# A change to a kernel

A Trainium2 kernel in raw Bass. Each change is traced through the code before it is run; then its result is given, and at the end why.

## The inputs

From the reference program:

~~~python
D_MODEL = 1024
BATCH = 1
SEQ = 512
DEPTH = 2
DEC_BATCH = 8
DEC_SEQ = 4
PAST_LEN = 1024
PAGE_SIZE = 128
W_CONV = D_MODEL // 4
W_POOL = D_MODEL // 4
W_ATTN = D_MODEL - W_CONV - W_POOL
N_HEADS = 8
HEAD_DIM = W_ATTN // N_HEADS
CONV_WIDTH = 3
POOL_WINDOWS = (2, 4, 8, 16)
POOL_GROUP = W_POOL // len(POOL_WINDOWS)
POOL_PREV = max(POOL_WINDOWS) - 1
IDX_HEADS = 8
IDX_DIM = 64
TOPK_MAX = 256
NUM_BUCKETS = 32
MAX_DISTANCE = 128
D_FF = ((8 * D_MODEL // 3 + 127) // 128) * 128
Q_BLOCK = 128
EPS = 1e-6
SPLITS = (W_CONV, W_CONV, W_CONV, W_POOL, W_ATTN, W_ATTN, W_ATTN, IDX_HEADS * IDX_DIM, IDX_DIM, IDX_HEADS)
D_IN = sum(SPLITS)
kernel_name = "hymba_conv_pool_dsa_macaron_step"
_drawn_inputs = setup_inputs
def setup_inputs(seed: int = 0) -> dict:
    key = jax.random.key(seed)
    ks = jax.random.split(key, 32)
    n_pages = PAST_LEN // PAGE_SIZE
    n_used = DEC_BATCH * n_pages
    n_phys = n_used + max(1, n_used // 4)
    f32 = jnp.float32
    def nrm(k, shape, scale=1.0):
        return jax.random.normal(k, shape, f32) * scale
    def gain(k, shape):
        return 1.0 + 0.01 * jax.random.normal(k, shape, f32)
    page_table = jax.random.permutation(ks[7], n_phys)[:n_used].reshape(DEC_BATCH, n_pages).astype(jnp.int32)
    return {
        'x_prompt': nrm(ks[0], (BATCH, SEQ, D_MODEL)),
        'x_sample': nrm(ks[1], (DEC_BATCH, DEC_SEQ, D_MODEL)),
        'cache_k': nrm(ks[2], (DEPTH, n_phys, PAGE_SIZE, N_HEADS, HEAD_DIM)),
        'cache_v': nrm(ks[3], (DEPTH, n_phys, PAGE_SIZE, N_HEADS, HEAD_DIM)),
        'cache_kidx': nrm(ks[4], (DEPTH, n_phys, PAGE_SIZE, IDX_DIM)),
        'state_conv': nrm(ks[5], (DEPTH, DEC_BATCH, CONV_WIDTH - 1, W_CONV)),
        'state_pool': nrm(ks[6], (DEPTH, DEC_BATCH, POOL_PREV, W_POOL)),
        'page_table': page_table,
        'norm_ffn1': gain(ks[8], (DEPTH, D_MODEL)),
        'ffn1_gate': nrm(ks[9], (DEPTH, D_MODEL, D_FF), D_MODEL ** -0.5),
        'ffn1_up': nrm(ks[10], (DEPTH, D_MODEL, D_FF), D_MODEL ** -0.5),
        'ffn1_down': nrm(ks[11], (DEPTH, D_FF, D_MODEL), D_FF ** -0.5),
        'norm_mix': gain(ks[12], (DEPTH, D_MODEL)),
        'w_in': nrm(ks[13], (DEPTH, D_MODEL, D_IN), D_MODEL ** -0.5),
        'conv_w': nrm(ks[14], (DEPTH, CONV_WIDTH, W_CONV), 0.5),
        'pool_w': nrm(ks[15], (DEPTH, len(POOL_WINDOWS), POOL_GROUP, POOL_GROUP), POOL_GROUP ** -0.5),
        'pool_scale': gain(ks[16], (DEPTH, W_POOL)),
        'w_o': nrm(ks[17], (DEPTH, D_MODEL, D_MODEL), D_MODEL ** -0.5),
        'norm_ffn2': gain(ks[18], (DEPTH, D_MODEL)),
        'ffn2_gate': nrm(ks[19], (DEPTH, D_MODEL, D_FF), D_MODEL ** -0.5),
        'ffn2_up': nrm(ks[20], (DEPTH, D_MODEL, D_FF), D_MODEL ** -0.5),
        'ffn2_down': nrm(ks[21], (DEPTH, D_FF, D_MODEL), D_FF ** -0.5),
        'rel_bias': nrm(ks[22], (NUM_BUCKETS, N_HEADS), 0.5),
        'norm_final': gain(ks[23], (D_MODEL,)),
    }
def setup_inputs(seed=0):
    import zlib
    import numpy as np
    out = dict(_drawn_inputs(seed))
    spreads = {}
    factors = {'norm_ffn1': 4.194,
     'norm_mix': 2.67,
     'pool_scale': 8.0,
     'norm_ffn2': 8.0,
     'norm_final': 5.796}
    for name, (base, spread) in spreads.items():
        noise = np.random.default_rng([zlib.crc32(name.encode()), seed]).standard_normal(out[name].shape)
        drawn = base * np.exp(spread * noise) if base else spread * noise
        out[name] = __import__('jax').numpy.asarray(drawn.astype(out[name].dtype))
    for name, factor in factors.items():
        out[name] = (out[name] * factor).astype(out[name].dtype)
    return out
~~~

## The kernel

This version passes the check below. Parts that the changes do not touch are left out, as marked.

~~~python
from contextlib import ExitStack
import numpy as np
import concourse.bass as bass
from concourse import mybir
F32 = mybir.dt.float32
F32R = mybir.dt.float32r
I32 = mybir.dt.int32
ACT = mybir.ActivationFunctionType
ALU = mybir.AluOpType
ds = bass.ds
P = 128
D, SEQ, DEPTH, DB, DT, PAST, PAGE = 1024, 512, 2, 8, 4, 1024, 128
DFF, NH, HD, IH, ID = 2816, 8, 64, 8, 64
WC, WP, WA = 256, 256, 512
NPG = PAST // PAGE
TOK = SEQ + DB * DT
HT = TOK // 2
KC = D // P
FB = DFF // 256
# ... lines 20 to 29 left out
RAW_SLOTS, SPLIT_SLOTS = 3, 6
# ... lines 31 to 37 left out
NTD, NTP = LS + DT - 1, SEQ + P - 1
# ... lines 39 to 47 left out
    pb, ph, pt = p // 32, p % 32 // 4, p % 4
# ... lines 49 to 65 left out
def bucket_one_hots():
    dist = np.concatenate([PAST + DT - 1 - np.arange(NTD), SEQ - 1 - np.arange(NTP)])
    n = np.maximum(dist, 0)
    nf = np.maximum(n, 1).astype(np.float32)
    large = 16 + (np.log(nf / 16) / np.float32(np.log(8.0)) * 16).astype(np.int32)
    b = np.where(n < 16, n, np.minimum(large, 31))
# ... lines 72 to 82 stand in the diff
V_AT = {1: 0, 3: 1, 5: 2, 7: 3, 10: 4, 12: 5, 14: 6, 16: 7}
MIX += ['PL0']
for _n in range(18):
    MIX += [f'PL{_n + 1}'] * (_n < 15) + [f'PT{_n - 1}'] * (1 <= _n < 17) + [f'PO{_n - 2}'] * (_n >= 2) + ['SO0'] * (_n == 8)
MIX += ['SO1']
MIX += [f'WO{n}' for n in range(8)]
MIX_NO = {n: i for i, n in enumerate(MIX)}
assert len(MIX_NO) == len(MIX)
# ... lines 91 to 102 left out
def trunk(nc, a):
    ctx = ExitStack()
    with ctx:
        sem_n = [0]
        def sem(name):
            sem_n[0] += 1
            return ctx.enter_context(nc.semaphore(name))
# ... lines 110 to 116 left out
        def at(name, shape, offset, dt=F32):
            return nc.alloc_sbuf_tensor_at(name, shape, dt, offset=offset)
        r_x, r_hhi, r_hlo = region(KC * TOK * 4), region(KC * TOK * 4), region(KC * TOK * 4)
        xT = at("xT", [P, KC, TOK], r_x)
        h_hi = at("h_hi", [P, KC, TOK], r_hhi, F32R)
        h_lo = at("h_lo", [P, KC, TOK], r_hlo, F32R)
        yT = at("yT", [P, KC, TOK], r_hlo)
        kpages0 = at("kpages0", [P, NPG, WA], r_hhi)
        keysT = at("keysT", [P, 4, LS], r_hlo)
        strip = at("strip", [P, NH, SEQ], r_hhi)
        r_cat = region(KC * TOK * 4)
        cat = at("cat", [P, KC, TOK], r_cat)
        act_hi = at("act_hi", [P, 2, TOK], r_cat, F32R)
        act_lo = at("act_lo", [P, 2, TOK], r_cat + 2 * TOK * 4, F32R)
        srelu = at("srelu", [P, 2, 3, LT], r_cat + 4 * TOK * 4)
        sq = at("sq", [P, 3, TOK], r_cat + 4 * TOK * 4)
        yst = at("yst", [P, 2, D], r_cat)
# ... lines 134 to 142 stand in the diff
        lg = at("lg", [P, 2, LS], r_raw)
        r_whi, r_wlo = region(SPLIT_SLOTS * 4096), region(SPLIT_SLOTS * 4096)
        w_hi = at("w_hi", [P, SPLIT_SLOTS, 1024], r_whi, F32R)
        w_lo = at("w_lo", [P, SPLIT_SLOTS, 1024], r_wlo, F32R)
        kpages = [kpages0, at("kpages1", [P, NPG, WA], r_wlo)]
        vpages = [at("vpages0", [P, NPG, WA], r_whi), at("vpages1", [P, NPG, WA], r_wlo), at("vpages2", [P, NPG, WA], r_hlo)]
        oh = at("oh", [32, NTD + NTP], r_whi)
        r_qk, r_q, r_cz = region(4 * TOK * 4), region(4 * TOK * 4), region(4 * TOK * 4)
        qi = at("qi", [P, 4, TOK], r_qk)
        kT = at("kT", [P, 4, TOK], r_qk)
        qT = at("qT", [P, 4, TOK], r_q)
        kipages = at("kipages", [P, DB, NPG, ID], r_q)
        cz = at("cz", [P, 4, TOK], r_cz)
# ... lines 156 to 161 stand in the diff
        ki = at("ki", [P, TOK], region(TOK * 4))
        wi = at("wi", [P, TOK], region(TOK * 4))
        NUX = 2 + SEQ + DB * 6
        ucx = at("ucx", [P, NUX], region(NUX * 4))
        NPX = 15 + SEQ + DB * 19
        r_pb = region(3 * 2720)
        pb = [at(f"pb{n}", [P, NPX], r_pb + 2720 * n) for n in range(3)]
        tp_sb = at("tp_sb", [NH, NTP], r_pb + 2720)
        conv_t = [at(f"conv_t{n}", [P, NUX], r_pb + 2720 * (1 + n)) for n in range(2)]
# ... lines 171 to 174 left out
        vn = at("vn", [P, 5, WA], r_vn)
# ... lines 176 to 178 left out
        rstd = at("rstd", [P, TOK], r_pb)
        vecs = at("vecs", [P, DEPTH * 32 + 8], region((DEPTH * 32 + 8) * 4))
        lv = at("lv", [P, 32], region(128))
# ... lines 182 to 185 left out
        qis = at("qis", [ID, DB, 32], region(1024))
# ... lines 187 to 189 left out
        rel_sb = at("rel_sb", [32, NH], region(32))
        relx = at("relx", [32, DT, P], r_wlo + 4096)
        epsb = at("epsb", [P, 1], region(32))
# ... lines 193 to 201 stand in the diff
        WOFF = {1: 0, 2: 2 * P, 3: 5 * P}
        ps = ctx.enter_context(nc.psum_tensor("ps", [P, 8, 512], F32))
        pair = lambda p, rows=P, n=HT: ps[0:rows, 2 * p:2 * p + 2, 0:n]
        loaded = [sem(f"raw_loaded{r}") for r in range(RAW_SLOTS)]
        units_hi = sem("units_hi")
        units_split = sem("units_split")
        tiles = sem("tiles")
# ... lines 209 to 214 stand in the diff
        s_xrow = [sem("xrow0"), sem("xrow1")]
        zeroed, relx_done, tp_done = sem("zeroed"), sem("relx_done"), sem("tp_done")
        lv_done, st_loaded, pw_loaded, st_done = sem("lv_done"), sem("st_loaded"), sem("pw_loaded"), sem("st_done")
        z_done, wt_done, relu_done, iacc_done = sem("z_done"), sem("wt_done"), sem("relu_done"), sem("iacc_done")
        kidx_loaded = sem("kidx_loaded")
        kit_done, score_mm, srelu_done, sc_done = sem("kit_done"), sem("score_mm"), sem("srelu_done"), sem("sc_done")
        topk, masks_done = sem("topk_steps"), sem("masks_done")
        pool_chain = sem("pool_chain")
        ucx_done, d_done, qz_done = sem("ucx_done"), sem("d_done"), sem("qz_done")
        keys_padded = sem("keys_padded")
        tail_done, pm_done, kin_done, nat_done = sem("tail_done"), sem("pm_done"), sem("kin_done"), sem("nat_done")
        k_loaded = [[sem(f"k_loaded{b}_{hf}") for hf in range(2)] for b in range(2)]
        v_loaded = [sem(f"v_loaded{b}") for b in range(3)]
        keys_odd = sem("keys_odd_done")
        keys_done, logit_mm, lg_done, lgb_done = sem("keys_done"), sem("logit_mm"), sem("lg_done"), sem("lgb_done")
        slog_done, sexp_done, snorm_done = sem("slog_done"), sem("sexp_done"), sem("snorm_done")
        ptr_done, sout_mm, sout_done = sem("ptr_done"), sem("sout_mm"), sem("sout_done")
        own_done = sem("own_done")
        strip_loaded = sem("strip_loaded")
        plog_done, pexp_done, pnorm_done = sem("plog_done"), sem("pexp_done"), sem("pnorm_done")
        ppt_done, po_done = sem("ppt_done"), sem("po_done")
        cathi_done, cat_ready = sem("cathi_done"), sem("cat_ready")
        out_nat = [sem("out_nat0"), sem("out_nat1")]
        out_small, y_done = sem("out_small"), sem("y_done")
        s_y = [sem("out_y0"), sem("out_y1")]
        passed = {n: sem(f"passed_{n}") for n in ("sp", "act", "pool", "dve", "pe")}
        def hold(eng, who, s, v):
            eng.wait_ge(s, v)
            eng.sem_inc(passed[who], 1)
        def unit0(l, ph):
            return l * U_LAYER + (0, U_FFN, U_FFN + U_MIX)[ph]
# ... lines 246 to 249 left out
        def T(l, name):
            return tile0(l, 1) + MIX_NO[name] + 1
        def norm_no(l, ph):
            return l * 3 + ph
        TAIL = SEQ - 15
        NEWROWS = DB * DT
        rows_of = lambda t: P if t < 4 else NEWROWS
# ... lines 257 to 259 left out
        def _(sp):
# ... lines 261 to 283 left out
                        hold(sp, "sp", tiles, tile0(l, 0) + 1)
# ... lines 285 to 307 left out
            for t in range(5):
                if t >= 2:
                    sp.wait_ge(tiles, t - 1)
                src = (a['x_prompt'][0, t * P:(t + 1) * P, :] if t < 4
# ... lines 312 to 325 left out
            with sp.Fori(0, DEPTH) as l:
                ffn(l, 0)
                hold(sp, "sp", tiles, tile0(l, 0) + 1)
# ... lines 329 to 333 left out
                for c in range(4):
                    k0, s = 4 * (c % 2), raw[:, c % 3, 0:512].rearrange("p (k n) -> p k n", k=4)
                    if c < 2:
                        load(l, 1, 0, c, s[:, :, 0:ID], w_in[l, :, k0:k0 + 4, C_KI:C_KI + ID])
                        sp.dma_start(s[:, :, ID:2 * ID], w_in[l, :, k0:k0 + 4, C_KI:C_KI + ID]).then_inc(loaded[c % 3], 16)
                    else:
                        load(l, 1, 0, c, s, w_in[l, :, k0:k0 + 4, D_IN - P:D_IN])
                def z_unit(n):
                    f0 = first_col[Z_TILES[n][:-1]] + P * int(Z_TILES[n][-1])
                    load(l, 1, 0, n + 2, k_rows(n + 2), w_in[l, :, :, f0:f0 + P])
                for n in range(2, 6):
                    z_unit(n)
                for n in range(6, 26):
# ... lines 347 to 364 stand in the diff
                for t in range(DT):
                    sp.dma_start(a['pool_sample'].rearrange("l b t (j c) -> l b t j c", c=P)[l, :, 11 + t, :, :],
                                 tail_st[15 + t:15 + t + 4 * DB - 3:4, :, :]).then_inc(out_small, 16)
                for t in range(2):
                    sp.dma_start(a['conv_sample'].rearrange("l b t (j c) -> l b t j c", c=P)[l, :, t, :, :],
                                 conv_st[4 + t:4 + t + 6 * DB - 5:6, :, 0:P]).then_inc(out_small, 16)
                sp.dma_start(a['conv_prompt'].rearrange("l b t (j c) -> l (b t) j c", c=P)[l, :, :, :], conv_st[0:2, :, P:2 * P]).then_inc(out_small, 16)
                pages(l, 0, 0, NPG, vpages[0], cv, v_loaded[0])
                hold(sp, "sp", s_scr, 16)
                hold(sp, "sp", tiles, T(l, f'KT{DB - 2}_3'))
                for h in range(NH):
                    src = bass.AP(a['scratch'].tensor, h * P * NTP + P - 1, [[NTP - 1, P], [1, SEQ]])
                    sp.dma_start(strip[:, h, :], src).then_inc(strip_loaded, 16)
                for b in range(1, DB):
                    if b == 1:
                        hold(sp, "sp", tiles, T(l, f'KT{DB - 1}_3'))
# ... lines 381 to 385 left out
                hold(sp, "sp", tiles, T(l, 'PTN1'))
# ... lines 387 to 399 left out
        def _(act):
# ... lines 401 to 404 left out
            def hi(l, ph, i, c, n=1024, slot_free=None):
# ... lines 406 to 408 left out
                act.activation(w_hi[:, c % 6, 0:n], raw[:, c % 3, 0:n], ACT.Copy).then_inc(units_hi, 1)
            AHEAD = 3
            def squares(k, xready, early=True, ahead=None):
                for c in range(KC):
# ... lines 413 to 416 left out
                    act.activation(sq[:, slot, :], xT[:, c, :], ACT.Square).then_inc(sq_done, 1)
                    if ahead is not None and 4 <= c < 4 + AHEAD:
                        hi(ahead[0], ahead[1], 0, c - 4, ahead[2])
            def root(stats_done):
                act.wait_ge(tiles, stats_done)
                act.activation(halves(rstd[:, :]), pair(0), ACT.Sqrt, scale=1.0 / D, bias=epsb[:, 0:1]).then_inc(rt_done, 1)
# ... lines 423 to 430 stand in the diff
                root(t0 + 1)
                if f == 0:
                    hi(l, ph, 0, 0)
# ... lines 434 to 438 left out
                def act_high(i, down_done):
                    act.wait_ge(tiles, down_done)
                    for m in range(2):
                        act.wait_ge(gu_done, s0 + 2 * i + m + 1)
                        act.activation(act_hi[:, m, :], gated[:, m, :], ACT.Copy).then_inc(acthi_done, 1)
# ... lines 444 to 458 left out
            act.activation(tp_sb[:, 0:512], ps[0:NH, 4, :], ACT.Copy).then_inc(tp_done, 1)
            act.activation(tp_sb[:, 512:NTP], ps[0:NH, 5, 0:NTP - 512], ACT.Copy).then_inc(tp_done, 1)
# ... lines 461 to 463 left out
            with act.Fori(0, DEPTH) as l:
                act.wait_ge(lv_done, l + 1)
                ffn(l, 0)
                root(T(l, 'STATS'))
                act.wait_ge(tiles, T(l, 'ST'))
                act.activation(states[:, :, :], ps[:, 2:4, 0:136], ACT.Copy).then_inc(st_done, 1)
# ... lines 470 to 476 stand in the diff
                    act.wait_ge(tiles, T(l, name))
                    act.activation(halves(zdst[name]), pair((Z_NO[name] + 2) % 4), ACT.Copy).then_inc(z_done, 1)
                def hi_m(c):
                    prev = c - 6
                    name = ('KI' if prev < 2 else Z_TILES[max(prev - 2, 1)] if prev < 28 else f'WO{prev - 28}')
                    hi(l, 1, 0, c, slot_free=T(l, name))
# ... lines 483 to 491 left out
                for n in range(12):
                    L = (2 + n // 4) * P
                    act.wait_ge(tiles, T(l, f'IS{n}'))
                    if n >= 2:
                        act.wait_ge(iacc_done, l * 27 + 2 * (n - 1))
                    act.activation(prelu[:, n % 2, :, 0:L], pair(2 + n % 2, P, L), ACT.Relu, scale=ID ** -0.5).then_inc(relu_done, 1)
                hold(act, "act", wt_done, l * 6 + 6)
                for b in range(DB):
                    act.wait_ge(tiles, T(l, f'KIT{b}'))
                    if b >= 2:
                        hold(act, "act", score_mm, l * DB + b - 1)
                    act.activation(kidxT[:, b % 2, 0:PAST].rearrange("p (a b) -> p a b", a=2), pair(2 + b % 2, ID, 512), ACT.Copy).then_inc(kit_done, 1)
                    act.activation(kidxT[:, b % 2, PAST:PAST + DT], ki[0:ID, SEQ + DT * b:SEQ + DT * (b + 1)], ACT.Copy).then_inc(kit_done, 1)
                    if b == 4:
                        act.wait_ge(score_mm, l * DB + 4)
                        act.activation(srelu[:, 0, :, :], ps[:, 0:3, 0:LT], ACT.Relu, scale=ID ** -0.5).then_inc(srelu_done, 1)
                act.wait_ge(score_mm, l * DB + DB)
                act.activation(srelu[:, 1, :, :], ps[:, 0:3, 0:LT], ACT.Relu, scale=ID ** -0.5).then_inc(srelu_done, 1)
                act.wait_ge(tiles, T(l, 'SC'))
                act.activation(work_s[:, :].rearrange("p (a b) -> p a b", a=3), ps[0:32, 4:7, 0:LT], ACT.Copy).then_inc(sc_done, 1)
                def tail_and_pooled(j):
                    act.wait_ge(tiles, T(l, f'TL{j}'))
                    act.activation(tail_st[:, j, :], ps[0:47, 0, 0:P], ACT.Copy).then_inc(tail_done, 1)
                    act.activation(conv_st[:, j, 0:P], ps[0:6 * DB, 1, 0:P], ACT.Copy).then_inc(tail_done, 1)
                    act.activation(conv_st[0:2, j, P:2 * P], ps[0:2, 1, P:2 * P], ACT.Copy).then_inc(tail_done, 1)
                    act.wait_ge(tiles, T(l, f'PM{j}'))
                    act.activation(halves(cat[:, 2 + j, :]), pair(1), ACT.Copy, scale=lv[:, POOL_SC + j:POOL_SC + j + 1]).then_inc(pm_done, 1)
                z_with_hi(6, 18)
                hi_m(22)
# ... lines 521 to 544 stand in the diff
                        if j == 0 and b > 0:
                            hold(act, "act", logit_mm, l * DB + b)
                        act.activation(keysT[:, :, 256 * j:256 * j + 256], ps[:, 4:6, :].rearrange("p a (c n) -> p (a c) n", n=256),
                                       ACT.Copy).then_inc(keys_done, 1)
                    act.activation(keysT[:, :, PAST:PAST + DT], kT[:, :, SEQ + DT * b:SEQ + DT * (b + 1)], ACT.Copy).then_inc(keys_done, 1)
                    if b % 4 == 3:
                        act.wait_ge(logit_mm, l * DB + b + 1)
                        act.activation(lg[:, b // 4, :].rearrange("p (a b) -> p a b", a=3), ps[:, 0:3, 0:LT], ACT.Copy, scale=SCALE).then_inc(lg_done, 1)
# ... lines 553 to 557 left out
                for n in range(18):
# ... lines 559 to 568 left out
                    if 1 <= n < 17:
                        L = ((n - 1) // 4 + 1) * P
                        act.wait_ge(tiles, T(l, f'PT{n - 1}'))
                        if n >= 2:
                            act.wait_ge(tiles, T(l, f'PO{n - 2}'))
                        act.activation(pTp[:, :, 0:L], pair(2, P, L), ACT.Copy).then_inc(ppt_done, 1)
                    if n == 16:
                        act.wait_ge(d_done, l * 2 + 2)
                        for c in range(4):
                            act.activation(h_hi[:, c, :], cat[:, c, :], ACT.Copy).then_inc(cathi_done, 1)
# ... lines 579 to 583 left out
                for c in range(4, KC):
                    act.activation(h_hi[:, c, :], cat[:, c, :], ACT.Copy).then_inc(cathi_done, 1)
                for n in range(3, 8):
                    hi_m(28 + n)
                squares(norm_no(l, 2), x0(l, 2), ahead=(l, 2, 1024))
                ffn(l, 1)
# ... lines 590 to 596 stand in the diff
                    act.wait_ge(s_y[t % 2], 16 * (t // 2))
                b0 = 2 * (t % 4)
                act.activation(yst[0:rows_of(t), t % 2, :].rearrange("p (a b) -> p a b", a=2), ps[0:rows_of(t), b0:b0 + 2, :], ACT.Copy).then_inc(y_done, 1)
        @block.gpsimd
        def _(pool):
# ... lines 602 to 609 stand in the diff
                        lo(l, ph, j, c)
                for c in range(U_FFN - 2, U_FFN):
                    lo(l, ph, 0, c)
            pool.memset(pw[:, :, :], 0.0).then_inc(zeroed, 1)
            pool.wait_ge(tiles, T_START)
            pool.sem_inc(units_split, RAW_SLOTS)
            with pool.Fori(0, DEPTH) as l:
                ffn(l, 0)
                steps = [0]
                def link(ins):
                    steps[0] += 1
                    ins.then_inc(pool_chain, 1)
                    hold(pool, "pool", pool_chain, l * POOL_CHAIN + steps[0])
# ... lines 623 to 629 stand in the diff
                    link(pool.memset(ucx[:, 0:2], 0.0))
                    link(pool.tensor_copy(ucx_new[:, :, 0:2], new(states[:, j, 120:136], 2)))
# ... lines 632 to 664 stand in the diff
                    link(pool.tensor_tensor(m[:, 15:31], w[:, 15:31], cst[:, CO['rcnt'] + 16 * j:CO['rcnt'] + 16 * j + 16], ALU.mult))
# ... lines 666 to 682 stand in the diff
                for h in range(NH):
                    r = 64 * (h % 2)
# ... lines 685 to 699 stand in the diff
                    pool.tensor_tensor(lg[:, g, :], lg[:, g, :], bias_s[:, :], ALU.add).then_inc(lgb_done, 1)
                for c in range(28, 36):
                    lo(l, 1, 0, c)
# ... lines 703 to 705 left out
        def _(dve):
            def add_square(k, c):
# ... lines 708 to 710 left out
                dve.tensor_tensor(sq[:, 0, :], sq[:, 0, :], sq[:, 1 + c % 2, :], ALU.add).then_inc(ssum_done, 1)
            def norm(l, k):
                dve.wait_ge(rt_done, k + 1)
# ... lines 714 to 729 stand in the diff
                t0, s0, xb = tile0(l, ph), (l * 2 + f) * 2 * FB, x0(l, ph)
                norm((l, ph), norm_no(l, ph))
                def gate_up(i, tile, again):
                    for m in range(2):
# ... lines 734 to 737 left out
                        dve.tensor_tensor(halves(gated[:, m, :]), pair(2 + m), halves(silu[:, m, :]), ALU.mult).then_inc(gu_done, 1)
                def act_low(i):
                    for m in range(2):
                        dve.wait_ge(acthi_done, s0 + 2 * i + m + 1)
                        dve.tensor_tensor(act_lo[:, m, :], gated[:, m, :], act_hi[:, m, :].bitcast(F32), ALU.subtract).then_inc(act_ready, 1)
                def add_down(i, tile, last=False):
                    for c in range(KC):
                        dve.wait_ge(x_updates, xb + 8 * i)
                        dve.wait_ge(tiles, tile + c)
                        dve.scalar_tensor_tensor(halves(xT[:, c, :]), pair(c % 4), 0.5, halves(xT[:, c, :]), ALU.mult, ALU.add).then_inc(x_updates, 1)
# ... lines 748 to 778 left out
            with dve.Fori(0, DEPTH) as l:
# ... lines 780 to 788 left out
                for e in range(2):
                    for c in range(4):
                        src = (qi[0:ID, c, SEQ:TOK] if e == 0 else ps[0:ID, 1, 32 * (c + 1):32 * (c + 2)])
# ... lines 792 to 848 left out
                def s_norm(g):
# ... lines 850 to 853 left out
                    dve.tensor_scalar(lg[:, g, :], lg[:, g, :], sstat[:, g, 3:4], None, ALU.mult).then_inc(snorm_done, 1)
                    dve.wait_ge(snorm_done, n0 + 2)
                    if g == 1:
                        dve.wait_ge(tiles, T(l, 'PTN0'))
                    new_p = lg[:, g, PAST:PAST + DT].unsqueeze(1).to_broadcast([P, DB, DT])
                    dve.tensor_tensor(pnew[:, :].rearrange("p (b t) -> p b t", t=DT), new_p,
                                      C('own_batch', n=32, off=32 * g).rearrange("p (b t) -> p b t", t=DT), ALU.mult).then_inc(snorm_done, 1)
                def s_transposed(g):
                    dve.wait_ge(tiles, T(l, f'PTR{g}'))
                    dve.tensor_copy(pTs[g][:, :, :].rearrange("p (a k) n -> p a (k n)", a=2), pair((2, 0)[g], P, 512)).then_inc(ptr_done, 1)
                    dve.wait_ge(tiles, T(l, f'PTN{g}'))
                    dve.tensor_copy(pTn[g][:, :], ps[0:32, (6, 2)[g], 0:P]).then_inc(ptr_done, 1)
                def s_own(g):
                    dve.wait_ge(sout_mm, l * DB + 4 * g + 4)
                    dve.tensor_tensor(o_own[:, :].rearrange("p (h d) -> p h d", h=NH), ps[:, 7, :].rearrange("p (h d) -> p h d", h=NH),
                                      C('own_head').unsqueeze(2).to_broadcast([P, NH, HD]), ALU.mult).then_inc(own_done, 1)
# ... lines 870 to 875 stand in the diff
                s_transposed(0)
                s_norm(1)
                s_transposed(1)
                def p_logits(n):
                    qb, c = n // 4, n % 4
# ... lines 881 to 888 stand in the diff
                    dve.wait_ge(tiles, T(l, f'PL{n}'))
                    dve.scalar_tensor_tensor(probs[:, n % 2, :, 0:L], pair(n % 2, P, L), SCALE,
                                             strip[:, 2 * c:2 * c + 2, SEQ - L:SEQ], ALU.mult, ALU.add).then_inc(plog_done, 1)
                    hold(dve, "dve", plog_done, l * 64 + 4 * n + 1)
                    mask = C('causal') if qb == 0 else work_p[:, WOFF[qb]:WOFF[qb] + L]
                    for e in range(2):
                        row = probs[:, n % 2, e, 0:L]
                        dve.tensor_tensor_reduce(out=row, in0=row, in1=mask, scale=1.0, scalar=2 * NEG, op0=ALU.add, op1=ALU.max,
                                                 accum_out=stat[:, n % 2, e:e + 1]).then_inc(plog_done, 1)
                    dve.wait_ge(plog_done, l * 64 + 4 * n + 3)
                    dve.tensor_scalar(stat[:, n % 2, 2:4], stat[:, n % 2, 0:2], -1.0, None, ALU.mult).then_inc(plog_done, 1)
                def p_norm(n):
# ... lines 901 to 904 left out
                    for e in range(2):
                        row = probs[:, n % 2, e, 0:L]
                        dve.tensor_scalar(row, row, stat[:, n % 2, 6 + e:7 + e], None, ALU.mult).then_inc(pnorm_done, 1)
# ... lines 908 to 918 left out
                for c in range(KC):
                    dve.wait_ge(cathi_done, l * KC + c + 1)
                    dve.tensor_tensor(h_lo[:, c, :], cat[:, c, :], h_hi[:, c, :].bitcast(F32), ALU.subtract).then_inc(cat_ready, 1)
                for c in range(KC):
                    dve.wait_ge(tiles, T(l, f'WO{c}'))
                    dve.tensor_tensor(halves(xT[:, c, :]), pair(c % 4), halves(xT[:, c, :]), ALU.add).then_inc(x_updates, 1)
# ... lines 925 to 930 left out
        def _(pe):
            ones = C('ones')
            def split_ready(l, ph, i, c):
                pe.wait_ge(units_split, unit0(l, ph) + 6 * i + c + 1 + RAW_SLOTS)
            def product(out, w0, w1, xh, xl, first, last):
                for w, x in ((w0, xh), (w0, xl), (w1, xh)):
                    for hf in range(2):
                        ins = pe.matmul(out[:, hf, :], w, x[:, HT * hf:HT * (hf + 1)],
                                        start=first and w is w0 and x is xh, stop=last and w is w1)
                return ins
            def unit_tile(c, p, ks, wait_h=None, first=True, last=True):
# ... lines 942 to 948 stand in the diff
            def stats(k):
                pe.wait_ge(ssum_done, (k + 1) * (KC - 1))
                for hf in range(2):
                    ins = pe.matmul(pair(0)[:, hf, :], ones, sq[:, 0, HT * hf:HT * (hf + 1)], start=True, stop=True)
# ... lines 953 to 1006 left out
            with pe.Fori(0, DEPTH) as l:
# ... lines 1008 to 1020 left out
                def z(n):
                    split_ready(l, 1, 0, n + 2)
                    unit_tile(n + 2, (n + 2) % 4, range(KC)).then_inc(tiles, 1)
# ... lines 1024 to 1069 left out
                def tail(j):
# ... lines 1071 to 1073 left out
                    pe.transpose(ps[0:2, 1, P:2 * P], ucx[:, SEQ:SEQ + 2], ident).then_inc(tiles, 1)
# ... lines 1075 to 1080 left out
                for n in range(6, 18):
                    if n in (8, 9):
                        pe.wait_ge(sc_done, l + 1)
                    if n >= 10:
                        pe.wait_ge(z_done, l * 26 + n - 3)
                    z(n)
# ... lines 1087 to 1093 stand in the diff
                        pe.wait_ge(pm_done, l * 2 + 1)
# ... lines 1095 to 1101 stand in the diff
                ins.then_inc(tiles, 1)
                for t in range(5):
                    r, bank = rows_of(t), 2 * ((t + 1) % 4)
                    if t == 3:
# ... lines 1106 to 1123 stand in the diff
                        hold(pe, "pe", keys_done, l * 24 + 3 * ((m - 2) // 4) + (m - 2) % 4 // 2 + 1)
                    if j % 2 == 0:
                        hold(pe, "pe", k_loaded[b % 2][j // 2], l * 4 * 64 + (b // 2 + 1) * 64)
# ... lines 1127 to 1129 left out
                            ins = pe.transpose(ps[:, 4 + 2 * (j % 2) + c // 2, col:col + P], kpages[b % 2][:, pg, P * c:P * (c + 1)], ident)
                    ins.then_inc(tiles, 1)
                def logits(b):
# ... lines 1133 to 1138 stand in the diff
                    hold(pe, "pe", keys_odd, l * 16 + 2 * b + 2)
                    r = 32 * (b % 4)
                    for t in range(3):
# ... lines 1142 to 1249 left out
def kernel(**inputs):
# ... lines 1251 to 1262 left out
    aps['scratch'] = nc.dram_tensor("bias_by_distance", (NH, P, NTP), F32, kind="Internal").ap()
# ... lines 1264 to 1266 left out
~~~

## The check

Each version is built for the chip and then run in the instruction-level simulator with its race detector on. The run must end, and the outputs must be finite and agree with the reference within bounds. A version can fail by a data race, a semaphore race, a deadlock, NaN or inf, wrong values, a read of memory that it has not written, or a refusal by the build. The simulator fills memory that was never written with NaN and refuses most reads of bytes that still belong to an earlier tile. The race detector takes semaphore waits and drains, with what follows from them, as order. Queue order serves between TensorE's matmuls and transposes, except in the row-tile case below; on another engine it does not order a compute instruction's write after an earlier compute instruction's read, whatever the distance. It also counts as data races, when nothing orders them, two engines on one PSUM bank and 32-partition quadrant, reads included; two matmuls from different row tiles of one tiling mode into one bank and quadrant; and two Pool instructions in which different Q7 cores both read or both write the same 16 partitions, the cores being counted from each operand's start partition. A wait on an engine's compute instruction covers its earlier compute instructions. Most reads of SBUF or PSUM bytes last written under another tensor's name are refused, padding included.

## Change 1, to the kernel above

~~~diff
--- before.py
+++ after.py
@@ -72,11 +72,11 @@
     return (np.arange(32)[:, None] == b[None, :]).astype(np.float32)
 Z_TILES = ['KI', 'WI', 'QI0', 'QI1', 'QI2', 'QI3',
            'CG0', 'XIN0', 'BG0', 'U0', 'Q0', 'Q1', 'Q2', 'Q3', 'K0', 'K1', 'K2', 'K3',
-           'V0', 'V1', 'V2', 'V3', 'CG1', 'XIN1', 'BG1', 'U1']
+           'CG1', 'XIN1', 'BG1', 'U1', 'V0', 'V1', 'V2', 'V3']
 Z_NO = {n: i for i, n in enumerate(Z_TILES)}
 MIX = ['STATS', 'ST'] + Z_TILES[:6] + ['WT'] + [f'IS{n}' for n in range(12)]
-MIX += [f'KIT{b}' for b in range(DB)] + ['SC'] + Z_TILES[6:18] + ['TL0', 'PM0'] + Z_TILES[18:22]
-MIX += ['KIN'] + [f'NT{n}' for n in range(5)] + Z_TILES[22:]
+MIX += [f'KIT{b}' for b in range(DB)] + ['SC'] + Z_TILES[6:18] + ['TL0', 'PM0'] + Z_TILES[18:]
+MIX += ['KIN'] + [f'NT{n}' for n in range(5)]
 for _b in range(DB):
     MIX += [f'KT{_b}_0', f'KT{_b}_1'] + ['TL1', 'PM1'] * (_b == 4) + [f'KT{_b}_2', f'KT{_b}_3']
 MIX += ['MX0', 'MX1', 'PTR0', 'PTN0', 'PTR1', 'PTN1']
@@ -134,9 +134,9 @@
         r_sg = region(4 * TOK * 4)
         silu = at("silu", [P, 2, TOK], r_sg)
         gated = at("gated", [P, 2, TOK], r_sg + 2 * TOK * 4)
-        normed = at("normed", [P, 2, TOK], r_sg)
+        normed = at("normed", [P, 4, TOK], r_sg)
         prelu = at("prelu", [P, 2, 2, SEQ], r_sg)
-        kn_stage = at("kn_stage", [P, 2, WA], r_sg)
+        v_sb = at("v_sb", [P, 4, TOK], r_sg)
         probs = at("probs", [P, 2, 2, SEQ], r_sg)
         r_raw = region(RAW_SLOTS * 4096)
         raw = at("raw", [P, RAW_SLOTS, 1024], r_raw)
@@ -156,6 +156,8 @@
         r_ws = region(LS * 4)
         pTs = [at("pTs0", [P, NPG, P], r_whi + 16384), at("pTs1", [P, NPG, P], r_cz)]
         pTn = [at("pTn0", [32, P], r_whi + 20480), at("pTn1", [32, P], r_ws + 2048)]
+        kn_stage = at("kn_stage", [P, 4, WA], r_whi + 16384)
+        kn_last = at("kn_last", [DB * DT, WA], r_wlo + 16384)
         o_own = at("o_own", [P, WA], r_ws)
         pnew = at("pnew", [P, 32], r_whi + 20992)
         pTp = at("pTp", [P, 2, SEQ], r_cz + 4096)
@@ -193,9 +195,10 @@
         pt_sb = at("pt_sb", [1, DB * NPG], region(DB * NPG * 4), I32)
         vrows = at("vrows", [P, P], r_wlo + 8192)
         srow = at("srow", [P, 2, WC], r_vn + 4096)
-        tail_st = at("tail_st", [47, 2, P], r_sg + 5376)
-        conv_st = at("conv_st", [6 * DB, 2, 2 * P], r_sg + 6400)
-        ki_st = at("ki_st", [P, 5, ID], r_sg + 4096)
+        r_stage = r_cat + 4 * TOK * 4 + 4096
+        tail_st = at("tail_st", [47, 2, P], r_stage + 1280)
+        conv_st = at("conv_st", [6 * DB, 2, 2 * P], r_stage + 2304)
+        ki_st = at("ki_st", [P, 5, ID], r_stage)
         C = lambda name, rows=P, n=None, off=0: cst[0:rows, CO[name] + off:CO[name] + off + (n or _CW[name])]
         ident = C('ident')
         halves = lambda ap: ap.rearrange("p (a b) -> p a b", a=2)
@@ -209,6 +212,8 @@
         x_updates = sem("x_updates")
         sq_done, ssum_done, rt_done, rstd_done = sem("sq_done"), sem("ssum_done"), sem("rt_done"), sem("rstd_done")
         normed_done, hhi_done, h_ready = sem("normed_done"), sem("hhi_done"), sem("h_ready")
+        gained = sem("gained")
+        h_odd = sem("h_odd_ready")
         silu_done, gu_done = sem("silu_done"), sem("gu_done")
         acthi_done, act_ready = sem("acthi_done"), sem("act_ready")
         s_in, s_oh, s_scr = sem("start_loads"), sem("onehots_loaded"), sem("bias_scratch")
@@ -347,18 +352,19 @@
                     z_unit(n)
                 def keys(b):
                     for hf in range(2):
-                        hold(sp, "sp", tiles, T(l, f'KT{b - 2}_{2 * hf + 1}' if b >= 2 else 'U1'))
+                        hold(sp, "sp", tiles, T(l, f'KT{b - 2}_{2 * hf + 1}' if b >= 2 else 'V3'))
                         pages(l, b, 4 * hf, 4, kpages[b % 2], ck, k_loaded[b % 2][hf])
+                keys(0)
                 hold(sp, "sp", kin_done, l * 2 + 2)
                 sp.dma_start(a['kidx_prompt'].rearrange("l b (t p) d -> l p (b t) d", p=P)[l, :, :, :], ki_st[:, 0:4, :]).then_inc(out_small, 16)
                 sp.dma_start(a['kidx_sample'].rearrange("l b t d -> l (b t) d")[l, :, :], ki_st[0:NEWROWS, 4, :]).then_inc(out_small, 16)
                 for t in range(5):
                     hold(sp, "sp", nat_done, l * 10 + 2 * t + 2)
-                    for n, rows in (('k', kn_stage[0:rows_of(t), t % 2, :]), ('v', vn[0:rows_of(t), t, :])):
+                    for n, rows in (('k', kn_stage[:, t, :] if t < 4 else kn_last[:, :]), ('v', vn[0:rows_of(t), t, :])):
                         dst = (a[n + '_prompt'].rearrange("l b s h d -> l (b s) (h d)")[l, t * P:(t + 1) * P, :] if t < 4
                                else a[n + '_sample'].rearrange("l b s h d -> l (b s) (h d)")[l, :, :])
                         sp.dma_start(dst, rows).then_inc(out_nat[t % 2], 16)
-                for b in range(DB):
+                for b in range(1, DB):
                     keys(b)
                 hold(sp, "sp", tail_done, l * 6 + 6)
                 sp.dma_start(a['pool_prompt'].rearrange("l b t (j c) -> l (b t) j c", c=P)[l, :, :, :], tail_st[0:15, :, :]).then_inc(out_small, 16)
@@ -423,8 +429,11 @@
             def split_h(l, ph):
                 for c in range(KC):
                     act.wait_ge(normed_done, norm_no(l, ph) * KC + c + 1)
-                    act.activation(h_hi[:, c, :], normed[:, c % 2, :], ACT.Copy,
+                    act.activation(h_hi[:, c, :], normed[:, c % 4, :], ACT.Copy,
                                    scale=lv[:, 8 * ph + c:8 * ph + c + 1]).then_inc(hhi_done, 1)
+                    if c % 2:
+                        act.activation(normed[:, c % 4, :], normed[:, c % 4, :], ACT.Copy,
+                                       scale=lv[:, 8 * ph + c:8 * ph + c + 1]).then_inc(gained, 1)
             def ffn(l, f):
                 ph = 2 * f
                 t0, s0 = tile0(l, ph), (l * 2 + f) * 2 * FB
@@ -470,7 +479,7 @@
                 split_h(l, 1)
                 zdst = {'KI': ki[:, :], 'WI': wi[:, :]}
                 for c in range(4):
-                    zdst |= {f'QI{c}': qi[:, c, :], f'Q{c}': qT[:, c, :], f'K{c}': kT[:, c, :], f'V{c}': cz[:, c, :]}
+                    zdst |= {f'QI{c}': qi[:, c, :], f'Q{c}': qT[:, c, :], f'K{c}': kT[:, c, :], f'V{c}': v_sb[:, c, :]}
                 for j in range(2):
                     zdst |= {n + str(j): cz[:, q, :] for q, n in enumerate(('CG', 'XIN', 'BG', 'U'))}
                 def z(name):
@@ -521,24 +530,18 @@
                 hi_m(23)
                 act.wait_ge(iacc_done, l * 27 + 24)
                 tail_and_pooled(0)
-                for n in range(18, 22):
+                for n in range(18, 26):
+                    if n < 22:
+                        hi_m(n + 6)
                     z(Z_TILES[n])
-                for c in range(24, 26):
-                    hi_m(c)
                 act.wait_ge(tiles, T(l, 'KIN'))
                 act.activation(ki_st[:, 0:4, :], ps[:, 0, 0:4 * ID].rearrange("p (t d) -> p t d", d=ID), ACT.Copy).then_inc(kin_done, 1)
                 act.activation(ki_st[0:NEWROWS, 4, :], ps[0:NEWROWS, 0, 4 * ID:5 * ID], ACT.Copy).then_inc(kin_done, 1)
                 for t in range(5):
                     act.wait_ge(tiles, T(l, f'NT{t}'))
-                    if t >= 2:
-                        act.wait_ge(out_nat[t % 2], l * (96, 64)[t % 2] + 32 * (t // 2))
                     bank = 2 * ((t + 1) % 4)
-                    act.activation(kn_stage[0:rows_of(t), t % 2, :], ps[0:rows_of(t), bank, :], ACT.Copy).then_inc(nat_done, 1)
+                    act.activation(kn_stage[:, t, :] if t < 4 else kn_last[:, :], ps[0:rows_of(t), bank, :], ACT.Copy).then_inc(nat_done, 1)
                     act.activation(vn[0:rows_of(t), t, :], ps[0:rows_of(t), bank + 1, :], ACT.Copy).then_inc(nat_done, 1)
-                for n in range(22, 26):
-                    if n < 24:
-                        hi_m(n + 4)
-                    z(Z_TILES[n])
                 for b in range(DB):
                     for j in (0, 2):
                         act.wait_ge(tiles, T(l, f'KT{b}_{j}'))
@@ -590,7 +593,7 @@
             root(T_START + DEPTH * T_LAYER + 1)
             for c in range(KC):
                 act.wait_ge(normed_done, 3 * DEPTH * KC + c + 1)
-                act.activation(yT[:, c, :], normed[:, c % 2, :], ACT.Copy, scale=vecs[:, DEPTH * 32 + c:DEPTH * 32 + c + 1]).then_inc(hhi_done, 1)
+                act.activation(yT[:, c, :], normed[:, c % 4, :], ACT.Copy, scale=vecs[:, DEPTH * 32 + c:DEPTH * 32 + c + 1]).then_inc(hhi_done, 1)
             for t in range(5):
                 act.wait_ge(tiles, T_START + DEPTH * T_LAYER + 2 + t)
                 if t >= 2:
@@ -602,8 +605,15 @@
             def lo(l, ph, i, c, n=1024):
                 hold(pool, "pool", units_hi, unit0(l, ph) + 6 * i + c + 1)
                 pool.tensor_tensor(w_lo[:, c % 6, 0:n], raw[:, c % 3, 0:n], w_hi[:, c % 6, 0:n].bitcast(F32), ALU.subtract).then_inc(units_split, 1)
+            def low_odd(l, ph):
+                k = norm_no(l, ph)
+                for c in range(1, KC, 2):
+                    hold(pool, "pool", gained, k * (KC // 2) + c // 2 + 1)
+                    pool.tensor_tensor(h_lo[:, c, :], normed[:, c % 4, :], h_hi[:, c, :].bitcast(F32), ALU.subtract).then_inc(h_odd, 1)
             def ffn(l, ph):
                 for c in range(4):
+                    if c == 2:
+                        low_odd(l, ph)
                     lo(l, ph, 0, c)
                 with pool.Fori(0, FB - 1) as j:
                     for c in range(4, 10):
@@ -623,7 +633,7 @@
                 new = lambda t, w: t.rearrange("p (b s) -> p b s", s=w)
                 ucx_new, ext_new = new(ucx[:, 2 + SEQ:NUX], 6), new(pb[0][:, 15 + SEQ:NPX], 19)
                 def conv_products(j):
-                    hold(pool, "pool", z_done, l * 26 + (10, 26)[j])
+                    hold(pool, "pool", z_done, l * 26 + (10, 22)[j])
                     hold(pool, "pool", st_done, l + 1)
                     if j == 1:
                         hold(pool, "pool", tiles, T(l, 'TL0'))
@@ -632,33 +642,37 @@
                     link(pool.tensor_tensor(ucx[:, 2:2 + SEQ], cz[:, 0, 0:SEQ], cz[:, 1, 0:SEQ], ALU.mult))
                     pool.tensor_tensor(ucx_new[:, :, 2:6], new(cz[:, 0, SEQ:TOK], DT), new(cz[:, 1, SEQ:TOK], DT), ALU.mult).then_inc(ucx_done, 1)
                     hold(pool, "pool", ucx_done, l * 2 + j + 1)
-                def conv_sum(j):
-                    hold(pool, "pool", s_scr, 16)
+                def conv_sum(j, part):
                     n = NUX - 2
                     t0, t1 = (t[:, 0:n] for t in conv_t)
                     tap = lambda q: lv[:, CONV_TAPS + 2 * q + j:CONV_TAPS + 2 * q + j + 1]
+                    if part == 1:
+                        link(pool.tensor_tensor(t0, t0, t1, ALU.add))
+                        link(pool.tensor_tensor(cat[:, j, 0:SEQ], t0[:, 0:SEQ], cz[:, 2, 0:SEQ], ALU.mult))
+                        link(pool.tensor_tensor(new(cat[:, j, SEQ:TOK], DT), new(conv_t[0][:, SEQ + 2:NUX], 6)[:, :, 0:DT],
+                                                new(cz[:, 2, SEQ:TOK], DT), ALU.mult))
+                        return
+                    hold(pool, "pool", s_scr, 16)
                     link(pool.tensor_scalar(t0, ucx[:, 0:n], tap(0), None, ALU.mult))
                     link(pool.tensor_scalar(t1, ucx[:, 1:n + 1], tap(1), None, ALU.mult))
                     link(pool.tensor_tensor(t0, t0, t1, ALU.add))
                     link(pool.tensor_scalar(t1, ucx[:, 2:n + 2], tap(2), None, ALU.mult))
-                    link(pool.tensor_tensor(t0, t0, t1, ALU.add))
-                    link(pool.tensor_tensor(cat[:, j, 0:SEQ], t0[:, 0:SEQ], cz[:, 2, 0:SEQ], ALU.mult))
-                    link(pool.tensor_tensor(new(cat[:, j, SEQ:TOK], DT), new(conv_t[0][:, SEQ + 2:NUX], 6)[:, :, 0:DT],
-                                            new(cz[:, 2, SEQ:TOK], DT), ALU.mult))
-                def windows(j):
+                def windows(j, part):
                     u, (e, s, w) = cz[:, 3, :], pb
+                    if part == 1:
+                        if j == 0:
+                            link(pool.tensor_tensor(w[64:P, 3:NPX], s[64:P, 3:NPX], s[64:P, 1:NPX - 2], ALU.add))
+                        else:
+                            link(pool.tensor_tensor(w[:, 3:NPX], s[:, 3:NPX], s[:, 1:NPX - 2], ALU.add))
+                            link(pool.tensor_tensor(s[:, 7:NPX], w[:, 7:NPX], w[:, 3:NPX - 4], ALU.add))
+                            link(pool.tensor_tensor(w[64:P, 15:NPX], s[64:P, 15:NPX], s[64:P, 7:NPX - 8], ALU.add))
+                        link(pool.tensor_copy(w[0:64, 15:NPX], s[0:64, 15:NPX]))
+                        return
                     link(pool.memset(e[:, 0:15], 0.0))
                     link(pool.tensor_copy(ext_new[:, :, 0:15], new(states[:, j, 0:120], 15)))
                     link(pool.tensor_copy(e[:, 15:15 + SEQ], u[:, 0:SEQ]))
                     link(pool.tensor_copy(ext_new[:, :, 15:19], new(u[:, SEQ:TOK], DT)))
                     link(pool.tensor_tensor(s[:, 1:NPX], e[:, 1:NPX], e[:, 0:NPX - 1], ALU.add))
-                    if j == 0:
-                        link(pool.tensor_tensor(w[64:P, 3:NPX], s[64:P, 3:NPX], s[64:P, 1:NPX - 2], ALU.add))
-                    else:
-                        link(pool.tensor_tensor(w[:, 3:NPX], s[:, 3:NPX], s[:, 1:NPX - 2], ALU.add))
-                        link(pool.tensor_tensor(s[:, 7:NPX], w[:, 7:NPX], w[:, 3:NPX - 4], ALU.add))
-                        link(pool.tensor_tensor(w[64:P, 15:NPX], s[64:P, 15:NPX], s[64:P, 7:NPX - 8], ALU.add))
-                    link(pool.tensor_copy(w[0:64, 15:NPX], s[0:64, 15:NPX]))
                 def pool_diff(j):
                     u, (d, m, w) = cz[:, 3, :], pb
                     link(pool.tensor_scalar(m[:, 15:NPX], w[:, 15:NPX], cst[:, CO['rwin'] + j:CO['rwin'] + j + 1], None, ALU.mult))
@@ -666,17 +680,23 @@
                     link(pool.tensor_tensor(d[:, 0:SEQ], m[:, 15:15 + SEQ], u[:, 0:SEQ], ALU.subtract))
                     pool.tensor_tensor(new(d[:, SEQ:TOK], DT), new(m[:, 15 + SEQ:NPX], 19)[:, :, 15:19], new(u[:, SEQ:TOK], DT), ALU.subtract).then_inc(d_done, 1)
                     hold(pool, "pool", d_done, l * 2 + j + 1)
-                for c in range(17):
+                for c in range(14):
+                    if c == 2:
+                        low_odd(l, 1)
                     lo(l, 1, 0, c, 512 if c < 4 else 1024)
                 conv_products(0)
+                lo(l, 1, 0, 14)
+                conv_sum(0, 0)
+                lo(l, 1, 0, 15)
+                conv_sum(0, 1)
+                lo(l, 1, 0, 16)
+                windows(0, 0)
                 lo(l, 1, 0, 17)
-                conv_sum(0)
+                hold(pool, "pool", units_split, unit0(l, 1) + 18 + RAW_SLOTS)
+                windows(0, 1)
                 lo(l, 1, 0, 18)
-                windows(0)
+                pool_diff(0)
                 lo(l, 1, 0, 19)
-                pool_diff(0)
-                lo(l, 1, 0, 20)
-                lo(l, 1, 0, 21)
                 hold(pool, "pool", z_done, l * 26 + 14)
                 hold(pool, "pool", tiles, T(l, 'SC'))
                 link(pool.memset(qz[:, :, :, :], 0.0))
@@ -685,15 +705,17 @@
                     ins = pool.tensor_copy(qz[r:r + 64, h // 2, :, DT * h:DT * (h + 1)], new(qT[r:r + 64, h // 2, SEQ:TOK], DT))
                     ins.then_inc(qz_done, 1)
                 hold(pool, "pool", qz_done, (l + 1) * NH)
-                for c in range(22, 28):
+                for c in range(20, 28):
                     lo(l, 1, 0, c)
-                hold(pool, "pool", tiles, T(l, 'U1'))
+                conv_products(1)
+                hold(pool, "pool", tiles, T(l, 'V3'))
                 pool.memset(keysT[:, :, PAST + DT:LS], 0.0).then_inc(keys_padded, 1)
                 hold(pool, "pool", keys_padded, l + 1)
-                conv_products(1)
                 hold(pool, "pool", tiles, T(l, 'PM0'))
-                conv_sum(1)
-                windows(1)
+                for part in range(2):
+                    conv_sum(1, part)
+                for part in range(2):
+                    windows(1, part)
                 pool_diff(1)
                 for g in range(2):
                     hold(pool, "pool", lg_done, l * 2 + g + 1)
@@ -714,16 +736,17 @@
                 dve.reciprocal(rstd[:, :], rstd[:, :]).then_inc(rstd_done, 1)
                 dve.wait_ge(rstd_done, k + 1)
                 for c in range(KC):
-                    if c >= 2:
-                        dve.wait_ge(h_ready if l is not None else hhi_done, k * KC + c - 1)
-                    dve.tensor_tensor(normed[:, c % 2, :], xT[:, c, :], rstd[:, :], ALU.mult).then_inc(normed_done, 1)
-                    if c >= 1 and l is not None:
+                    if c >= 4:
+                        if l is None:
+                            dve.wait_ge(hhi_done, k * KC + c - 3)
+                        else:
+                            dve.wait_ge(h_odd if c % 2 else h_ready, k * (KC // 2) + c // 2 - 1)
+                    dve.tensor_tensor(normed[:, c % 4, :], xT[:, c, :], rstd[:, :], ALU.mult).then_inc(normed_done, 1)
+                    if c % 2 and l is not None:
                         low(l[0], l[1], k, c - 1)
-                if l is not None:
-                    low(l[0], l[1], k, KC - 1)
             def low(l, ph, k, c):
                 dve.wait_ge(hhi_done, k * KC + c + 1)
-                dve.scalar_tensor_tensor(h_lo[:, c, :], normed[:, c % 2, :], lv[:, 8 * ph + c:8 * ph + c + 1],
+                dve.scalar_tensor_tensor(h_lo[:, c, :], normed[:, c % 4, :], lv[:, 8 * ph + c:8 * ph + c + 1],
                                          h_hi[:, c, :].bitcast(F32), ALU.mult, ALU.subtract).then_inc(h_ready, 1)
             def ffn(l, f):
                 ph = 2 * f
@@ -870,6 +893,8 @@
                 def s_out(g):
                     dve.wait_ge(tiles, T(l, f'SO{g}'))
                     dve.tensor_copy(cat[:, 4:8, SEQ + 16 * g:SEQ + 16 * g + 16], ps[:, 7, 0:64].rearrange("p (c n) -> p c n", c=4)).then_inc(sout_done, 1)
+                hold(dve, "dve", out_nat[0], (l + 1) * 96)
+                hold(dve, "dve", out_nat[1], (l + 1) * 64)
                 s_logits(0)
                 s_logits(1)
                 s_norm(0)
@@ -881,8 +906,6 @@
                     L = (qb + 1) * P
                     if n == 0:
                         hold(dve, "dve", strip_loaded, (l + 1) * 16 * NH)
-                        hold(dve, "dve", out_nat[0], (l + 1) * 96)
-                        hold(dve, "dve", out_nat[1], (l + 1) * 64)
                         hold(dve, "dve", out_small, (l + 1) * 16 * OUT_SMALL + 16)
                     if n >= 2:
                         dve.wait_ge(tiles, T(l, f'PT{n - 2}'))
@@ -942,7 +965,7 @@
                 wh, wl = (w[:, c % 6, 0:P * len(ks)].rearrange("p (k n) -> p k n", k=len(ks)) for w in (w_hi, w_lo))
                 for n, k in enumerate(ks):
                     if wait_h is not None:
-                        pe.wait_ge(h_ready, wait_h + k + 1)
+                        pe.wait_ge(h_odd if k % 2 else h_ready, wait_h // 2 + k // 2 + 1)
                     ins = product(pair(p), wh[:, n, :], wl[:, n, :], h_hi[:, k, :], h_lo[:, k, :],
                                   first and n == 0, last and n == len(ks) - 1)
                 return ins
@@ -1087,7 +1110,7 @@
                 hold(pe, "pe", z_done, l * 26 + 16)
                 tail(0)
                 pool_product(0)
-                for n in range(18, 22):
+                for n in range(18, 26):
                     if n == 18:
                         pe.wait_ge(tail_done, l * 6 + 3)
                     elif n == 19:
@@ -1095,7 +1118,7 @@
                     else:
                         pe.wait_ge(z_done, l * 26 + n - 3)
                     z(n)
-                hold(pe, "pe", z_done, l * 26 + 22)
+                hold(pe, "pe", z_done, l * 26 + 26)
                 for t in range(5):
                     r = rows_of(t)
                     ins = pe.transpose(ps[0:r, 0, ID * t:ID * (t + 1)], ki[0:ID, P * t:P * t + r], ident[0:ID, 0:ID])
@@ -1106,18 +1129,14 @@
                         hold(pe, "pe", kin_done, l * 2 + 2)
                     if t == 4:
                         hold(pe, "pe", nat_done, l * 10 + 2)
-                    for q, src in enumerate((kT, cz)):
+                    for q, src in enumerate((kT, v_sb)):
                         for c in range(4):
                             ins = pe.transpose(ps[0:r, bank + q, P * c:P * (c + 1)], src[:, c, P * t:P * t + r], ident)
                     ins.then_inc(tiles, 1)
-                for n in range(22, 26):
-                    if n < 24:
-                        pe.wait_ge(nat_done, l * 10 + 2 * (n - 18))
-                    z(n)
                 def key_tile(b, j):
                     m = 4 * b + j
                     if m < 2:
-                        hold(pe, "pe", z_done, l * 26 + 25 + m)
+                        hold(pe, "pe", nat_done, l * 10 + 4 + 2 * m)
                     elif j % 2:
                         hold(pe, "pe", keys_odd, l * 16 + 2 * ((m - 2) // 4) + (m - 2) % 4 // 2 + 1)
                     else:
@@ -1133,6 +1152,7 @@
                     if b == 0:
                         hold(pe, "pe", qz_done, (l + 1) * NH)
                         hold(pe, "pe", keys_padded, l + 1)
+                        hold(pe, "pe", nat_done, (l + 1) * 10)
                     if b == 4:
                         hold(pe, "pe", pm_done, l * 2 + 2)
                     hold(pe, "pe", keys_done, l * 24 + 3 * b + 3)
~~~

### Trace

1. Hunks in order.
- `Z_TILES`, `MIX`: CG1..U1 move before V0..V3, and KIN/NT come after all z tiles.
- `normed` grows to 4 slots; `kn_stage` leaves `r_sg`; `v_sb` is new at `r_sg`.
- `kn_stage` [P,4,WA] goes to `r_whi + 16384`, `kn_last` to `r_wlo + 16384`.
- `tail_st`, `conv_st`, `ki_st` move to `r_stage` in `r_cat`.
- Semaphores `gained`, `h_odd` are added.
- SP: `keys(0)` moves earlier and waits on 'V3'; the DMA sources change.
- ACT `split_h`: slots are c % 4, with an added in-place gain for odd c.
- ACT: V goes to `v_sb`; the z loop is 18..25; the `out_nat` wait in the NT loop goes; yT reads c % 4.
- Pool: `low_odd`; conv_sum and windows in parts; new unit order; `conv_products(1)` waits on z_done 22.
- DVE `norm`: c % 4, `low` for even c only; the `out_nat` holds move before `s_logits(0)`.
- PE: `unit_tile` picks `h_odd` or `h_ready`; z 18..25 run before KIN; the `key_tile` and `logits` waits change.

2. Sizes. TOK = 544, so one row is 2176 B. `normed` with 4 slots is 8704 B, exactly `region(4 * TOK * 4)`; `v_sb` is the same. `kn_stage` is 4*512*4 = 8192 B, from 16384 to 24576, the end of the six 4096 B slots. `kn_last` is 2048 B at 16384 of `r_wlo`. `r_stage` starts at 8704+4096 = 12800 in `r_cat`: `ki_st` to 14080, `tail_st` to 15104, `conv_st` to 17152, below 17408. No region grows.

3. Norm with four slots, DVE side. For c=0..3 DVE writes slots 0..3 with no wait for the slot. At c=4 it waits on `h_ready` >= 4k + 1, the completed `low` of c=0, its own read of slot 0. At c=5 it waits on `h_odd` >= 4k + 1, Pool's read of slot 1. At c=6 it needs `h_ready` 4k+2, where `low(2)` was issued after c=3. At c=7 it needs `h_odd` 4k+2, Pool's c=3. Each count is reachable. The previous FFN's `gated` bytes under slots 2 and 3 were read before its last down product, and DVE's norm follows the root of sums built on those x updates. The DVE side is ordered, and it waits even for its own earlier reads.

4. ACT `split_h` by hand. c=0: wait `normed_done` 8k+1, write `h_hi[:, 0]` from slot 0. c=1: wait `normed_done` 8k+2, then
`act.activation(h_hi[:, c, :], normed[:, c % 4, :], ACT.Copy, scale=...).then_inc(hhi_done, 1)` reads slot 1. Next on the queue is
`act.activation(normed[:, c % 4, :], normed[:, c % 4, :], ACT.Copy, scale=...).then_inc(gained, 1)`, which writes slot 1. Is there anything between the two that covers the first one's read?

5. No ACT wait on `hhi_done` stands between them; `if c % 2:` follows directly. The next ACT wait is `normed_done` of c=2, after the write. The second instruction reads and writes slot 1 itself, but that does not order it after the first instruction's read. Could another engine's semaphore imply it? ACT's last wait is `normed_done` 8k+2, raised by DVE before the first activation, so no. The check's rule says that queue order on ACT does not order a write after an earlier read. This is therefore a write-after-read on `normed` slot 1 with nothing ordering it. The Trainium skill's ScalarE page notes that back-to-back ACTIVATEs overlap by about 93 ns, so the queue alone does not show the first complete when the second starts. It recurs for c = 1, 3, 5, 7 in every norm except the final one, starting with FFN 1 of layer 0.

6. Pool's `low_odd`. It holds `gained` at 4k + c//2 + 1: 1, 2, 3, 4 for the first norm. The wait on `gained` covers the `h_hi` write as an earlier ACT instruction. It then reads slot c % 4 with the gain applied and `h_hi`, and writes `h_lo`. The value matches gain*normed minus h_hi. Pool reaches this after units 0 and 1, whose highs ACT can supply; no cycle shows. Part of ACT's `ffn` is left out.

7. PE: `wait_h // 2 + k // 2 + 1` gives 1,1,2,2,3,3,4,4 beyond 4k if `wait_h` is 8k. The callers of `wait_h` are left out, and so is whether it is always 8k. FFN gate tiles need all eight rows, so `silu` and `gated` writes follow Pool's and DVE's reads of `normed`.

8. Stage buffers in `r_cat`. `srelu` slot 1 can overlap 12800 onward. Its readers precede 'SC', and ACT waits on `T(l, 'SC')` before `tail_st`. Later `cat[:, 5:8]` overlaps the stage bytes; the DVE hold on `out_small` at n == 0 precedes the prompt attention results, and SO0 comes at n == 8. This closes on what is printed.

9. `kn_stage` lies over w_hi slots 4 and 5. Units 22 and 23 are read by z(20) and z(21), before NT. Units 26 and 27 use slots 2 and 3. `pTs0`, `pTn0` and `pnew` share these bytes; DVE's holds of `out_nat` 96 and 64 come before `s_logits(0)`, so its later writes follow the DMA reads. Three tiles on the even semaphore at 32 each give 96, and two on the odd give 64. The dropped `out_nat` wait in ACT's loop is covered, because each t now has its own slot.

10. V and conv order. `v_sb` overlays `prelu`; ACT waited on `iacc_done` l*27+24 before `tail_and_pooled(0)`. CG1..U1 overwrite `cz` after ACT's wait on 'PM0', whose operand comes from `pool_diff(0)`. `conv_products(1)` needs z_done 22: 18 + 4. Correct. `key_tile` m = 0 and 1 wait on nat_done 4 and 6, covering t=1 (bank 4) and t=2 (bank 6); `logits(0)` waits for all 10, covering t=3 and t=4 in banks 0 to 3.

11. Weighing. The only fault found is the unguarded in-place gain on ACT, step 5. It does not depend on left-out lines and is met in the first norm on any schedule. Numbers would likely stay right, but the race detector should report two ACT accesses to `normed`. The residual doubt is how strictly the detector treats adjacent ACT instructions, plus the left-out callers of `wait_h`. The forecast is a data race.

Verdict before the run: it fails with a data race (chance of passing: 8 in 100).

### Result

The version passed the check.

## Why change 1 passed

A near version failed with a data race:

~~~text
RaceCondition: Serialization hazard (Pool instruction with Q7 core 4 reading SBUF partitions 64-79 then Pool instruction with Q7 core 0 reading SBUF partitions 64-79): the earlier instruction is Pool instruction #115 and engine Pool is only synchronized with Pool instructions through #114 when the current instruction issues; two Q7 cores both reading, or both writing, the same 16 SBUF partitions at the same time can corrupt data and hang the Pool engine (seen on trn2 hardware). Make the Pool engine wait for the earlier instruction's completion before it issues the current one.
Earlier instruction:
[cut]
~~~

From that version to this one:

~~~diff
--- before.py
+++ after.py
@@ -693,4 +693,5 @@
                 windows(0, 0)
                 lo(l, 1, 0, 17)
+                hold(pool, "pool", units_split, unit0(l, 1) + 18 + RAW_SLOTS)
                 windows(0, 1)
                 lo(l, 1, 0, 18)
~~~

The weakest place is `windows(0, 1)` directly after `lo(l, 1, 0, 17)` on Pool. `lo` works on all 128 partitions, so core 4 reads partitions 64-79. With j = 0, `windows(0, 1)` begins with `pool.tensor_tensor(w[64:P, 3:NPX], s[64:P, 3:NPX], s[64:P, 1:NPX - 2], ALU.add)`. Its operands start at partition 64, so core 0 reads 64-79. The case is decided by the check's rule, confirmed by the message, that cores are counted from the operand's start partition and two may not read the same 16 partitions unordered.

`hold(pool, "pool", units_split, unit0(l, 1) + 18 + RAW_SLOTS)` closes it: unit 17 is the 18th of its phase, and `RAW_SLOTS` is Pool's initial credit, so the count is met only when that `lo` is complete. The near version lacks only this line, and its message names core 4, then core 0, with Pool synchronized one instruction short.

In the kernel before the change, `lo(l, 1, 0, 18)` was followed by five linked full-width steps of `windows`. The first link's wait already covered the `lo`. Splitting `windows` put a `lo` right before the shifted add. For j = 1 no `lo` stands between the parts, and the `qz` copies follow the linked `memset`.

The trace in hindsight. Step 5 went wrong as a forecast. It applied the stated write-after-read rule to ACT's copy from `normed[:, c % 4, :]` and the in-place gain after it, and took a report as nearly certain. The printed code does contain that pair with no wait between, yet the run reported nothing. Why the detector accepts it is not shown; likely it matters that the second instruction also reads those bytes. The pass settles nothing about the chip. Step 5 noticed that the writer also reads the bytes and dismissed this without support, and step 11 then gave 8 percent.

No step visited the real risk. Step 1 listed "conv_sum and windows in parts", and step 6 followed Pool only through `low_odd`. No step compared `s[64:P, ...]` with the full-width `lo` issued just before it. The added `hold` on `units_split`, which feeds no data to `windows(0, 1)`, pointed there before the run.

To carry over. When a chain of Pool instructions is split and other Pool work placed between the parts, check each operand that starts off partition 0 against the preceding full-width instruction, and find the wait between them.
